# A change to a kernel

A Trainium2 kernel in Tile for eight cores. Each change is traced through the code before it is run; then its result is given, and at the end why.

## The inputs

From the reference program:

~~~python
D_MODEL = 1024
BATCH = 1
SEQ = 256
DEPTH = 2
CHUNK = 64
Q_BLOCK = 128
SPARSE_Q_BLOCK = 64
TOKEN_BLOCK = 128
D_MIX = D_MODEL
DIFF_WIDTH = D_MIX // 2
DSA_WIDTH = D_MIX - DIFF_WIDTH
DIFF_HEAD_DIM = 64
DIFF_V_DIM = 2 * DIFF_HEAD_DIM
DIFF_HEADS = DIFF_WIDTH // DIFF_V_DIM
DSA_HEAD_DIM = 64
DSA_HEADS = DSA_WIDTH // DSA_HEAD_DIM
IDX_HEADS = 4
IDX_DIM = 64
IDX_TOPK_MAX = 256
DIFF_QK_COLS = DIFF_HEADS * 2 * DIFF_HEAD_DIM
DIFF_V_COLS = DIFF_HEADS * DIFF_V_DIM
DSA_COLS = DSA_HEADS * DSA_HEAD_DIM
IDX_Q_COLS = IDX_HEADS * IDX_DIM
IN_WIDTHS = (DIFF_QK_COLS, DIFF_QK_COLS, DIFF_V_COLS, DSA_COLS, DSA_COLS, DSA_COLS, IDX_Q_COLS, IDX_DIM, IDX_HEADS)
V_SEGMENTS = (2, 5)
IN_COLS = sum(IN_WIDTHS)
PEER_HEADS = 8
PEER_N_KEYS = 128
PEER_N_EXPERTS = PEER_N_KEYS * PEER_N_KEYS
PEER_QUERY_DIM = 256
PEER_HALF_DIM = PEER_QUERY_DIM // 2
PEER_TOPK = 16
PLE_DIM = 256
LN_EPS = 1e-5
DEEPNORM_ALPHA = (2 * DEPTH) ** 0.25
DEEPNORM_BETA = (8 * DEPTH) ** -0.25
~~~

The reference program's inputs, by name, type and shape, before any split over the cores:

~~~text
x: bfloat16 [1, 256, 1024]
p: bfloat16 [2, 1, 256, 256]
ln_in_g: bfloat16 [1024]
ln_in_b: bfloat16 [1024]
w_in: bfloat16 [2, 1024, 3396]
w_out: bfloat16 [2, 1024, 1024]
diff_lambda: bfloat16 [2, 4, 64]
diff_subln_g: bfloat16 [2, 128]
ln1_g: bfloat16 [2, 1024]
ln1_b: bfloat16 [2, 1024]
peer_wq: bfloat16 [2, 1024, 2048]
peer_subkeys: bfloat16 [2, 8, 2, 128, 128]
peer_u: bfloat16 [2, 16384, 1024]
peer_v: bfloat16 [2, 16384, 1024]
ple_wg: bfloat16 [2, 1024, 1024]
ple_bg: bfloat16 [2, 1024]
ple_wp: bfloat16 [2, 256, 1024]
ln2_g: bfloat16 [2, 1024]
ln2_b: bfloat16 [2, 1024]
~~~

## The kernel

This version passes the check below.

~~~python
import math
from concourse import mybir
import concourse.bass as bass
from concourse.masks import make_identity
BF = mybir.dt.bfloat16
F32 = mybir.dt.float32
U32 = mybir.dt.uint32
ALU = mybir.AluOpType
ACT = mybir.ActivationFunctionType
AX = mybir.AxisListType
RG = [list(range(8))]
ALL8 = ("core_a", "core_b", "hbm")
ALPHA = 4.0 ** 0.25
EPS = 1e-5
NEG = -1e30
SENT = -3e38
I32 = mybir.dt.int32
BLOCKS = ((0, 2, 16), (2, 3, 5), (5, 11, 2))
NC_ = 69
FBASE = 130000.0
FRES = 2048.0
FMIN = -31.7
def input_shard_spec():
    return {
        "x": (None, ALL8, None),
        "p": (None, None, ALL8, None),
        "peer_wq": (None, None, ALL8),
        "peer_subkeys": (None, ALL8, None, None, None),
        "peer_u": (None, ALL8, None),
        "peer_v": (None, ALL8, None),
    }
def kernel(tc, ins, outs):
    nc = tc.nc
    E = mybir.EngineType
    with tc.sbuf_pool(name="const", bufs=1) as cp, tc.sbuf_pool(name="wts", bufs=1) as wp, \
            tc.sbuf_pool(name="stage", bufs=6) as sp, tc.sbuf_pool(name="act", bufs=1) as ap, \
            tc.psum_pool(name="psA", bufs=4) as psA, tc.psum_pool(name="psT", bufs=2) as psT, \
            tc.psum_pool(name="psB", bufs=2) as psB:
        pid = nc.partition_id()
        with tc.manual_schedule(engines={E.PE, E.DVE, E.Activation, E.SP, E.Pool}):
            _body(tc, nc, ins, outs[0], pid, cp, wp, sp, ap, psA, psT, psB)
def _body(tc, nc, ins, out, pid, cp, wp, sp, ap, psA, psT, psB):
    grp = pid // 2
    half = pid % 2
    V, S, P, T = nc.vector, nc.scalar, nc.gpsimd, nc.tensor
    SYNC = mybir.DependencyInfo(mybir.DependencyClass.Sync, mybir.DependencyReason.DATA)
    def after(load, inst):
        tc.add_manual_dep(load.ins, inst.ins.name, SYNC, reason="paced load")
    xs = ap.tile([32, 1024], BF, name="xs", tag="ln_st")
    nc.sync.dma_start(out=xs[:], in_=ins["x"][0])
    S.preload_act_table_set("natural_log_exp_and_others")
    vrow0 = cp.tile([16, 128], BF, name="vrow0")
    for i, nm in enumerate(("ln_in_g", "ln_in_b")):
        nc.sync.dma_start(out=vrow0[i * 8:i * 8 + 8, :], in_=ins[nm].rearrange("(k p) -> k p", p=128))
    voff = {nm: i * 16 for i, nm in enumerate(("ln1_g", "ln1_b", "ln2_g", "ln2_b"))}
    voff["sub"] = 64
    queue = []
    W = {}
    def bulk(tile, dst, src, paced):
        d = nc.sync.dma_start(out=dst, in_=src)
        if paced is not None:
            after(d, paced)
    def feed(n, paced=None):
        for _ in range(n):
            if queue:
                queue.pop(0)(paced)
    def lazy(key, mk):
        if key not in W:
            W[key] = mk()
        return W[key]
    def q_w(l):
        src = ins["w_in"][l]
        def mk():
            return wp.tile([128, 8, 1092], BF, name="w_in_sb", tag="w")
        def idx(paced):
            t = lazy(("w", l), mk)
            bulk(t, t[:, :, 768:1092], src[:, 3072:3396].rearrange("(k p) c -> p k c", p=128), paced)
        queue.append(idx)
        for s in (0, 1, 3, 4, 2, 5):
            def seg(paced, s=s):
                t = lazy(("w", l), mk)
                bulk(t, t[:, :, s * 128:(s + 1) * 128],
                     src[:, bass.ds(grp * 128 + s * 512, 128)].rearrange("(k p) c -> p k c", p=128), paced)
            queue.append(seg)
    def q_mat(key, name, l, tag):
        src = ins[name][l].rearrange("(k p) c -> p k c", p=128)
        for k in range(8):
            def one(paced, k=k):
                t = lazy((key, l), lambda: wp.tile([128, 8, 1024], BF, name=key + "_sb", tag=tag))
                bulk(t, t[:, k, :], src[:, k, :], paced)
            queue.append(one)
    def q_wq(l):
        src = ins["peer_wq"][l].rearrange("(k p) c -> p k c", p=128)
        for k in range(2):
            def one(paced, k=k):
                t = lazy(("wq", l), lambda: wp.tile([128, 8, 256], BF, name="wq_sb"))
                bulk(t, t[:, k * 4:k * 4 + 4, :], src[:, k * 4:k * 4 + 4, :], paced)
            queue.append(one)
    def q_wp(l):
        src = ins["ple_wp"][l].rearrange("(k p) c -> p k c", p=128)
        def one(paced):
            t = lazy(("wp", l), lambda: wp.tile([128, 2, 1024], BF, name="wp_sb"))
            bulk(t, t[:], src, paced)
        queue.append(one)
    def q_v(l):
        src = ins["peer_v"][l].rearrange("(i j) d -> j i d", j=128)
        for i in range(16):
            def one(paced, i=i):
                t = lazy(("v", l), lambda: wp.tile([128, 16, 1024], BF, name="v_sb", tag="v"))
                bulk(t, t[:, i, :], src[:, i, :], paced)
            queue.append(one)
    uraw = {0: [], 1: []}
    def q_u(l, i0, i1):
        src = ins["peer_u"][l].rearrange("(i j) d -> j i d", j=128)
        for i in range(i0, i1):
            def one(paced, i=i):
                t = sp.tile([128, 1024], BF, name="u_raw")
                uraw[l].append(t)
                bulk(t, t[:], src[:, i, :], paced)
            queue.append(one)
    q_w(0)
    feed(1)
    feed(1)
    ident = cp.tile([128, 128], BF, name="ident")
    make_identity(nc, ident[:])
    onesb = cp.tile([128, 128], BF, name="onesb")
    P.memset(onesb[:], 1.0 / 1024.0)
    epst = cp.tile([128, 1], F32, name="epst")
    P.memset(epst[:], EPS)
    tbias = cp.tile([128, 1], F32, name="tbias")
    P.memset(tbias[:], -0.5 * FBASE / FRES)
    tab = cp.tile([128, 8, 4], F32, name="tab")
    for c in range(8):
        P.memset(tab[:, c, 0:1], float(128 * (c % 2)))
        P.memset(tab[:, c, 1:2], -(2.0 ** (-2 * (c // 2) - 2)))
        P.memset(tab[:, c, 2:3], float(c * 32))
        P.memset(tab[:, c, 3:4], float(c % 2))
    core = cp.tile([128, 1, 4], F32, name="core")
    ios = ap.tile([128, 256], F32, name="ios", tag="iacc")
    P.iota(ios[:], pattern=[[1, 256]], base=0, channel_multiplier=0, allow_small_or_imprecise_dtypes=True)
    iop = ap.tile([128, 256], F32, name="iop", tag="grv0")
    P.iota(iop[:], pattern=[[1, 256]], base=0, channel_multiplier=-1, allow_small_or_imprecise_dtypes=True)
    qz = cp.tile([128, 8, 128], BF, name="qz")
    P.memset(qz[:], 0.0)
    mx = cp.tile([128, 8, 2, 32], BF, name="mx")
    P.memset(mx[:], 0.0)
    self_f = cp.tile([128, 2, 32], F32, name="self_f")
    P.iota(self_f[:], pattern=[[128, 2], [-1, 32]], base=0, channel_multiplier=1, allow_small_or_imprecise_dtypes=True)
    iotar = cp.tile([128, 128, 8], BF, name="iotar")
    P.iota(iotar[:], pattern=[[-1, 128], [0, 8]], base=127, channel_multiplier=0, allow_small_or_imprecise_dtypes=True)
    ioki = cp.tile([128, 128], I32, name="ioki")
    P.iota(ioki[:], pattern=[[-1, 128]], base=127, channel_multiplier=0)
    vec = cp.tile([128, 66], F32, name="vec")
    vec0 = cp.tile([128, 16], F32, name="vec0")
    def ln_T(xb, sq, x32, gcol, bcol, last=False, vec=None):
        ps = psA.tile([128, 2, 32], F32, name="mm")
        for a, src in ((0, xb), (1, sq)):
            for k in range(8):
                T.matmul(ps[:, a, :], lhsT=onesb[:], rhs=src[:, k, :], start=(k == 0), stop=(k == 7))
        mean = ap.tile([128, 32], F32, name="ln_mean")
        V.tensor_copy(mean[:], ps[:, 0, :])
        m2 = ap.tile([128, 32], F32, name="ln_nm2")
        S.activation(m2[:], ps[:, 0, :], ACT.Square)
        var = ap.tile([128, 32], F32, name="ln_var")
        rstd = ap.tile([128, 32], F32, name="ln_rstd")
        xc = ap.tile([128, 8, 32], F32, name="ln_xc", tag="ln_xc")
        xg = ap.tile([128, 8, 32], F32, name="ln_xg", tag="ln_xg")
        xn = ap.tile([128, 8, 32], F32, name="ln_xn", tag="ln_xn")
        hb = ap.tile([128, 8, 32], BF, name="ln_hb")
        hv = (slice(0, 4), slice(4, 8))
        def bt(t):
            return t[:].unsqueeze(1).to_broadcast([128, 4, 32])
        def bk(c, h):
            return vec[:, c + h * 4:c + h * 4 + 4].unsqueeze(2).to_broadcast([128, 4, 32])
        V.tensor_sub(xc[:, hv[0]], x32[:, hv[0]], bt(mean))
        V.scalar_tensor_tensor(var[:], ps[:, 1, :], EPS, m2[:], op0=ALU.add, op1=ALU.subtract)
        lg = ap.tile([128, 32], F32, name="ln_lg")
        S.activation(lg[:], var[:], ACT.Ln)
        S.activation(rstd[:], lg[:], ACT.Exp, scale=-0.5)
        V.tensor_sub(xc[:, hv[1]], x32[:, hv[1]], bt(mean))
        for h in range(2):
            V.tensor_mul(xg[:, hv[h]], xc[:, hv[h]], bk(gcol, h))
        for h in range(2):
            V.tensor_mul(xn[:, hv[h]], xg[:, hv[h]], bt(rstd))
        for h in range(2):
            hb_i = V.tensor_add(hb[:, hv[h]], xn[:, hv[h]], bk(bcol, h))
        h32 = ap.tile([128, 8, 32], F32, name="ln_h32")
        if not last:
            V.tensor_add(h32[:], xn[:], vec[:, bcol:bcol + 8].unsqueeze(2).to_broadcast([128, 8, 32]))
        return hb, h32, hb_i
    xtp = psT.tile([128, 8, 32], BF, name="tp")
    for k in range(8):
        T.transpose(xtp[:, k, :], xs[:, k * 128:(k + 1) * 128], ident[0:32, 0:32])
    xb0 = ap.tile([128, 8, 32], BF, name="ln_xb")
    sq0 = ap.tile([128, 8, 32], BF, name="ln_sq")
    V.tensor_copy(xb0[:], xtp[:])
    S.activation(sq0[:], xb0[:], ACT.Square)
    vps = psT.tile([128, 16], BF, name="tp")
    T.transpose(vps[:], vrow0[:], ident[0:16, 0:16])
    V.tensor_copy(vec0[:], vps[:])
    hb, h32, hb_i = ln_T(xb0, sq0, xb0, 0, 8, vec=vec0)
    vrow = cp.tile([66, 128], BF, name="vrow")
    for nm in ("ln1_g", "ln1_b", "ln2_g", "ln2_b"):
        S.dma_start(out=vrow[voff[nm]:voff[nm] + 16, :], in_=ins[nm].rearrange("l (k p) -> (l k) p", p=128))
    S.dma_start(out=vrow[64:66, :], in_=ins["diff_subln_g"][:, :])
    lamv = ap.tile([128, 512], BF, name="lamv", tag="gsd1")
    S.dma_start(out=lamv[:], in_=ins["diff_lambda"].rearrange("l a d -> (l a d)").unsqueeze(0).to_broadcast([128, 512]))
    skr = cp.tile([128, 4, 128], BF, name="skr")
    prow = cp.tile([32, 2, 256], BF, name="prow")
    bgr = cp.tile([8, 2, 128], BF, name="bgr")
    def q_small(paced):
        bulk(skr, skr[:], ins["peer_subkeys"].rearrange("l h c k d -> k (l h c) d"), paced)
        bulk(prow, prow[:], ins["p"].rearrange("l b t d -> t (l b) d"), paced)
        bulk(bgr, bgr[:], ins["ple_bg"].rearrange("l (k p) -> k l p", p=128), paced)
    def allgather(dst, src, pat):
        with tc.collective(replica_groups=RG, shared_outs=[dst], sems=1) as cc:
            (recv,) = cc.sems
            n = cc.remote_dma_broadcast_einops(dst, src, remote_sem=recv, repeat=pat)
            cc.wait_inc(recv, n, acquire=[dst])
    def alltoall(dst, src, pat):
        with tc.collective(replica_groups=RG, shared_outs=[dst], sems=1) as cc:
            (recv,) = cc.sems
            n = cc.remote_dma_broadcast_einops(dst, src, remote_sem=recv, rearrange=pat)
            cc.wait_inc(recv, n, acquire=[dst])
    def send(cc, i, dst, src, buf):
        n = cc.remote_dma_broadcast_einops(dst, src, remote_sem=cc.sems[i], rearrange="R p S f -> S p R f")
        cc.wait_inc(cc.sems[i], n, acquire=[buf])
    def gather_h(hb, nm, tag):
        t = ap.tile([128, 2, 8, 4, 32], BF, name=nm, tag=tag)
        with tc.collective(replica_groups=RG, shared_outs=[t[:, 0], t[:, 1]], sems=2) as cc:
            for h in range(2):
                n = cc.remote_dma_broadcast_einops(t[:, h].rearrange("p r k t -> p r (k t)"),
                                                   hb[:, h * 4:h * 4 + 4].rearrange("p k t -> p (k t)"),
                                                   remote_sem=cc.sems[h], repeat="R p f -> S p R f")
                cc.wait_inc(cc.sems[h], n, acquire=[t[:, h]])
        return t
    def hk(t, k):
        return t[:, k // 4, :, k % 4, :]
    hT = gather_h(hb, "hT", "R1")
    q_u(0, 0, 5)
    q_mat("wo", "w_out", 0, "wo")
    q_u(0, 5, 11)
    q_wq(0)
    q_u(0, 11, 16)
    queue.insert(2, queue.pop(5))
    queue.insert(4, queue.pop(6))
    queue.insert(8, q_small)
    feed(11, hb_i)
    V.tensor_copy(core[:], tab[:, bass.ds(pid, 1), :])
    c128h, cslope, ct0, chalf = (core[:, 0, i:i + 1] for i in range(4))
    def mk_wik(l):
        w = W[("w", l)]
        wik = ap.tile([128, 8, 128], BF, name="wik")
        W[("wik", l)] = wik
        V.tensor_copy(wik[:, :, 0:64], w[:, :, 1024:1088])
        V.tensor_copy(wik[:, :, 64:128], w[:, :, 1024:1088])
    mk_wik(0)
    ce = cp.tile([128, 1], F32, name="ce")
    V.memset(ce[0:64, :], 64.0)
    V.memset(ce[64:128, :], 128.0)
    V.tensor_add(ce[:], ce[:], c128h)
    vmask = cp.tile([128, 256], F32, name="vmask")
    V.tensor_scalar(vmask[:], ios[:], ce[:, 0:1], NEG, op0=ALU.is_ge, op1=ALU.mult)
    dist = ap.tile([128, 256], F32, name="dist", tag="grv1")
    dist2 = ap.tile([128, 256], F32, name="dist2", tag="iacc")
    biasd = cp.tile([128, 256], BF, name="biasd")
    biass = cp.tile([128, 256], BF, name="biass")
    cslope2 = cp.tile([128, 1], F32, name="cslope2")
    dlt = cp.tile([8, 8, 32], BF, name="dlt")
    P.tensor_copy(dlt[:], ident[0:8, 0:8].unsqueeze(2).to_broadcast([8, 8, 32]))
    V.tensor_scalar(dist[:], iop[:], c128h, None, op0=ALU.subtract)
    V.scalar_tensor_tensor(dist[:], dist[:], -1.0, dist[:], op0=ALU.mult, op1=ALU.max)
    V.scalar_tensor_tensor(biasd[:], dist[:], cslope, vmask[:], op0=ALU.mult, op1=ALU.add)
    lam_init = [0.8 - 0.6 * math.exp(-0.3 * i) for i in range(2)]
    sel = cp.tile([128, 2, 32], BF, name="sel")
    nlam = cp.tile([128, 2], F32, name="nlam")
    gsub = cp.tile([128, 2], F32, name="gsub")
    skT = cp.tile([128, 4, 128], BF, name="skT")
    pT = cp.tile([128, 4, 32], BF, name="pT")
    lsum = cp.tile([128, 2, 2], F32, name="lsum")
    lexp = cp.tile([128, 2, 2], F32, name="lexp")
    lpr = ap.tile([128, 2, 2, 64], F32, name="lpr", tag="gsd0")
    def late_pool():
        P.tensor_scalar(cslope2[:], cslope, 2.0, None, op0=ALU.mult)
        P.tensor_scalar(dist2[:], dist[:], cslope2[:, 0:1], None, op0=ALU.mult)
        P.tensor_add(biass[:], dist2[:], vmask[:])
        lv = lamv[:].rearrange("p (l a b d) -> p l a b d", l=2, a=2, b=2)
        for l in range(2):
            P.tensor_mul(lpr[:, l], lv[:, l, :, 0, :], lv[:, l, :, 1, :])
        P.tensor_scalar(sel[:], self_f[:], ct0, None, op0=ALU.is_equal)
    late_pool()
    lscr = ap.tile([128, 64], F32, name="lscr", tag="osq")
    small = []
    def late_b():
        for l in range(2):
            for a in range(2):
                S.activation(lscr[:], lpr[:, l, a, :], ACT.Identity, accum_out=lsum[:, l, a:a + 1])
        S.activation(lexp[:], lsum[:], ACT.Exp)
        vps = psT.tile([128, 66], BF, name="tp")
        T.transpose(vps[:], vrow[:], ident[0:66, 0:66])
        small.append(lambda: V.tensor_copy(vec[:], vps[:]))
        for l in range(2):
            small.append(lambda l=l: V.tensor_sub(nlam[:, l:l + 1], lexp[:, l, 1:2], lexp[:, l, 0:1]))
            gs = vec[:, voff["sub"] + l:voff["sub"] + l + 1]
            small.append(lambda l=l, gs=gs: V.tensor_scalar(gsub[:, l:l + 1], gs, 1.0 - lam_init[l], None, op0=ALU.mult))
            small.append(lambda l=l: V.tensor_scalar_add(nlam[:, l:l + 1], nlam[:, l:l + 1], -lam_init[l]))
    def late_c():
        skp = psT.tile([128, 4, 128], BF, name="tp")
        for i in range(4):
            T.transpose(skp[:, i, :], skr[:, i, :], ident[:])
        S.copy(skT[:], skp[:])
        ptp = psT.tile([128, 4, 32], BF, name="tp")
        for l in range(2):
            for k in range(2):
                T.transpose(ptp[:, l * 2 + k, :], prow[:, l, k * 128:(k + 1) * 128], ident[0:32, 0:32])
        S.copy(pT[:], ptp[:])
    def gap():
        if small:
            small.pop(0)()
    def warm(n):
        if n:
            ps = psA.tile([128, 512], F32, name="mm")
            for _ in range(n):
                T.matmul(ps[:], lhsT=ident[:], rhs=iotar[:, 0:64, :].rearrange("p a b -> p (a b)"), start=True, stop=True)
    UT = {}
    ucount = {0: 0, 1: 0}
    def units(l, n, eng):
        for _ in range(n):
            i = ucount[l]
            if i >= 16:
                return
            if l not in UT:
                UT[l] = wp.tile([128, 16, 8, 128], BF, name="UT", tag="UT")
            while not uraw[l]:
                feed(1)
            ucount[l] += 1
            u = uraw[l].pop(0)
            tp = psT.tile([128, 8, 128], BF, name="tp")
            for k in range(8):
                T.transpose(tp[:, k, :], u[:, k * 128:(k + 1) * 128], ident[:])
            if eng == "S":
                S.copy(UT[l][:, i], tp[:])
            else:
                V.tensor_copy(UT[l][:, i], tp[:])
    ps = psA.tile([128, 512], F32, name="mm")
    for _ in range(14):
        T.matmul(ps[:], lhsT=ident[:], rhs=onesb[:].unsqueeze(1).to_broadcast([128, 4, 128]), start=True, stop=True)
    for l in range(2):
        w = W[("w", l)]
        wik = W[("wik", l)]
        hq = ap.tile([128, 8, 128], BF, name="hq")
        hN = ap.tile([128, 8, 256], BF, name="hN", tag="R2")
        for h in range(2):
            V.tensor_copy(hq[:, h * 4:h * 4 + 4].rearrange("p k (r t) -> p r k t", r=4), hT[:, h, bass.ds(half * 4, 4)])
        def projP(ps, c0, q, ks, wt=None):
            for k in ks:
                lw = w[:, k, c0:c0 + 128] if wt is None else wt[:, k, :]
                T.matmul(ps[:], lhsT=lw, rhs=hq[:, k, :] if q else hk(hT, k), start=(k == 0), stop=(k == 7))
        def projT(c0, n, q, wt=None):
            ps = psA.tile([128, n], F32, name="mm")
            projP(ps, c0, q, range(8), wt)
            return ps
        ikp = psA.tile([128, 256], F32, name="mm")
        qps = [psA.tile([128, 128], F32, name="mm") for _ in range(2)]
        for ks in (range(4), range(4, 8)):
            projP(ikp, 0, False, ks, wik)
            if ks[0] == 4:
                ikT = ap.tile([128, 256], BF, name="ikT")
                S.copy(ikT[:], ikp[:])
            for a in range(2):
                projP(qps[a], 768 + a * 128, True, ks)
        for a in range(2):
            ps = qps[a]
            V.tensor_copy(qz[0:64, a * 2, :], ps[0:64, :])
            if a == 0:
                S.copy(qz[64:128, a * 2 + 1, :], ps[64:128, :])
            else:
                V.tensor_copy(qz[64:128, a * 2 + 1, :], ps[64:128, :])
        iwp = psA.tile([128, 4], F32, name="mm")
        for k in range(8):
            T.matmul(iwp[:], lhsT=hq[:, k, :], rhs=w[:, k, 1088:1092], start=(k == 0), stop=(k == 7))
        iw = ap.tile([128, 4], F32, name="iw")
        iw_i = V.tensor_copy(iw[:], iwp[:])
        for h in range(2):
            V.tensor_copy(hN[:, h * 4:h * 4 + 4].rearrange("p k (r t) -> p r k t", r=8), hT[:, h])
        feed(4, iw_i)
        acc = ap.tile([128, 256], F32, name="iacc", tag="iacc")
        rls = []
        for a in range(2):
            dp = psB.tile([128, 2, 256], F32, name="pb")
            for b in range(2):
                T.matmul(dp[:, b, :], lhsT=qz[:, a * 2 + b, :], rhs=ikT[:], start=True, stop=True)
            rl = ap.tile([128, 2, 256], F32, name=f"irelu{a}", tag=("psw", "psw2")[a])
            for b in range(2):
                S.activation(rl[:, b, :], dp[:, b, :], ACT.Relu)
            rls.append(rl)
        prev = vmask
        for a in range(2):
            for b in range(2):
                V.scalar_tensor_tensor(acc[:], rls[a][:, b, :], iw[:, a * 2 + b:a * 2 + b + 1], prev[:], op0=ALU.mult, op1=ALU.add)
                prev = acc
        m8 = ap.tile([128, 8, 8], F32, name="im8")
        def topk_max(r):
            r_ = V.max(m8[:, r, :], acc[:])
            gap()
            return r_
        def topk_rep(r):
            r_ = V.match_replace(acc[:], m8[:, r, :], acc[:], SENT)
            gap()
            return r_
        ps = projT(0, 128, True)
        S.mul(qz[0:64, 4, :], ps[0:64, :], 0.125)
        S.mul(qz[64:128, 5, :], ps[64:128, :], 0.125)
        ps = projT(128, 256, False)
        dkT = ap.tile([128, 256], BF, name="dkT")
        S.copy(dkT[:], ps[:])
        if l == 0:
            late_b()
        units(l, 1, "S")
        dsp = psB.tile([128, 2, 256], F32, name="pb")
        for m in range(2):
            T.matmul(dsp[:, m, :], lhsT=qz[:, 4 + m, :], rhs=dkT[:], start=True, stop=False)
            T.matmul(dsp[:, m, :], lhsT=ident[:], rhs=biasd[:], start=False, stop=True)
        topk_max(0)
        topk_rep(0)
        feed(4, topk_max(1))
        dmx = ap.tile([128, 2], F32, name="dmx")
        V.tensor_reduce(dmx[:, 0:1], dsp[:, 0, :], axis=AX.X, op=ALU.max, negate=True)
        topk_rep(1)
        V.tensor_reduce(dmx[:, 1:2], dsp[:, 1, :], axis=AX.X, op=ALU.max, negate=True)
        topk_max(2)
        units(l, 1, "S")
        ps = projT(384, 128, True)
        S.mul(qz[0:64, 6, :], ps[0:64, :], 0.125)
        S.mul(qz[64:128, 7, :], ps[64:128, :], 0.125)
        ps = projT(512, 256, False)
        skTt = ap.tile([128, 256], BF, name="skTt")
        S.copy(skTt[:], ps[:])
        dpe = ap.tile([128, 2, 256], BF, name="dpe")
        dsm = ap.tile([128, 2], F32, name="dsm")
        for m in range(2):
            S.activation(dpe[:, m, :], dsp[:, m, :], ACT.Exp, bias=dmx[:, m:m + 1], accum_out=dsm[:, m:m + 1])
        units(l, 1, "S")
        vv = ap.tile([128, 2, 256], BF, name="vv")
        for tk in range(2):
            ps = psA.tile([128, 2, 128], F32, name="mm")
            for c, c0 in ((0, 256), (1, 640)):
                for k in range(8):
                    T.matmul(ps[:, c, :], lhsT=hN[:, k, tk * 128:(tk + 1) * 128], rhs=w[:, k, c0:c0 + 128], start=(k == 0), stop=(k == 7))
            S.copy(vv[:, tk, :], ps[:].rearrange("p a b -> p (a b)"))
        topk_rep(2)
        topk_max(3)
        drc = ap.tile([128, 2], F32, name="drc")
        V.reciprocal(drc[:], dsm[:])
        topk_rep(3)
        dc1 = ap.tile([128, 1], F32, name="dc1")
        V.tensor_mul(dc1[:], drc[:, 1:2], nlam[:, l:l + 1])
        dp0 = ap.tile([128, 256], BF, name="dp0")
        S.mul(dp0[:], dpe[:, 0, :], drc[:, 0:1])
        feed(1 if l == 0 else 3, topk_max(4))
        topk_rep(4)
        dp1 = ap.tile([128, 256], BF, name="dp1")
        S.mul(dp1[:], dpe[:, 1, :], dc1[:, 0:1])
        topk_max(5)
        topk_rep(5)
        feed(1, topk_max(6))
        topk_rep(6)
        topk_max(7)
        topk_rep(7)
        ssps = []
        for m in range(2):
            ssp = psB.tile([128, 256], F32, name="pb")
            T.matmul(ssp[:], lhsT=qz[:, 6 + m, :], rhs=skTt[:], start=True, stop=False)
            T.matmul(ssp[:], lhsT=ident[:], rhs=(biass if m == 0 else biasd)[:], start=False, stop=False)
            ssps.append(ssp)
        warm(2)
        tp = psA.tile([128, 2, 128], F32, name="mm")
        for k in range(2):
            for j, dpx in enumerate((dp0, dp1)):
                T.matmul(tp[:, k, :], lhsT=dpx[:, k * 128:(k + 1) * 128], rhs=ident[:], start=(j == 0), stop=(j == 1))
        wdT = ap.tile([128, 2, 128], BF, name="dfwT")
        S.copy(wdT[:], tp[:])
        ops = psA.tile([128, 128], F32, name="mm")
        for k in range(2):
            T.matmul(ops[:], lhsT=wdT[:, k, :], rhs=vv[:, k, 0:128], start=(k == 0), stop=(k == 1))
        osq = ap.tile([128, 128], F32, name="osq", tag="osq")
        oss = ap.tile([128, 1], F32, name="oss")
        S.activation(osq[:], ops[:], ACT.Square, accum_out=oss[:])
        olg = ap.tile([128, 1], F32, name="olg")
        S.activation(olg[:], oss[:], ACT.Ln, scale=1.0 / 128.0, bias=epst[:])
        orr = ap.tile([128, 1], F32, name="orr")
        S.activation(orr[:], olg[:], ACT.Exp, scale=-0.5)
        on = ap.tile([128, 128], BF, name="on")
        S.mul(on[:], ops[:], orr[:, 0:1])
        selm = ap.tile([128, 256], BF, name="selm")
        selm_i = V.tensor_scalar(selm[:], acc[:], -2e38, NEG, op0=ALU.is_gt, op1=ALU.mult)
        smx = ap.tile([128, 2], F32, name="smx")
        ssm = ap.tile([128, 2], F32, name="ssm")
        src_ = ap.tile([128, 2], F32, name="src_")
        spe = ap.tile([128, 2, 256], BF, name="spe")
        spn = ap.tile([128, 2, 256], BF, name="spn")
        spT = ap.tile([128, 4, 128], BF, name="spT")
        for m in range(2):
            T.matmul(ssps[m][:], lhsT=ident[:], rhs=selm[:], start=False, stop=True)
        osp = psA.tile([128, 128], F32, name="mm")
        tpo = psT.tile([128, 128], BF, name="tp")
        T.transpose(tpo[:], on[:], ident[:])
        warm(2)
        for m in range(2):
            V.tensor_reduce(smx[:, m:m + 1], ssps[m][:], axis=AX.X, op=ALU.max, negate=True)
            S.activation(spe[:, m, :], ssps[m][:], ACT.Exp, bias=smx[:, m:m + 1], accum_out=ssm[:, m:m + 1])
        S.mul(mx[:, bass.ds(half * 4, 4), 0, :], tpo[:].rearrange("p (s t) -> p s t", s=4), gsub[:, l:l + 1])
        units(l, 1, "S")
        for m in range(2):
            V.reciprocal(src_[:, m:m + 1], ssm[:, m:m + 1])
            V.tensor_scalar(spn[:, m, :], spe[:, m, :], src_[:, m:m + 1], None, op0=ALU.mult)
        for m in range(2):
            tp = psA.tile([128, 2, 128], BF, name="mm")
            for k in range(2):
                T.transpose(tp[:, k, :], spn[:, m, k * 128:(k + 1) * 128], ident[:])
            V.tensor_copy(spT[:, m * 2:m * 2 + 2, :], tp[:])
        for m in range(2):
            for k in range(2):
                T.matmul(osp[m * 64:(m + 1) * 64, :], lhsT=vv[:, k, 128 + m * 64:128 + (m + 1) * 64], rhs=spT[:, m * 2 + k, :], start=(k == 0), stop=(k == 1))
        mx_i = V.tensor_copy(mx[:, bass.ds(half * 4, 4), 1, :], osp[:].rearrange("p (s t) -> p s t", s=4))
        mr = ap.tile([128, 4, 2, 64], BF, name="mr")
        alltoall(mr[:].rearrange("p g h f -> p (g h) f"), mx[:].rearrange("p s a t -> p s (a t)"), "R p S f -> S p R f")
        feed(4, mx_i)
        units(l, 1, "V")
        units(l, 1, "S")
        units(l, 1, "S")
        mxT = ap.tile([128, 4, 64], BF, name="mxT")
        V.tensor_add(mxT[:], mr[:, :, 0, :], mr[:, :, 1, :])
        wo = W[("wo", l)]
        xb = ap.tile([128, 8, 32], BF, name="ln_xb")
        sq = ap.tile([128, 8, 32], BF, name="ln_sq")
        x32 = ap.tile([128, 8, 32], F32, name="ln_x32", tag="ln_st")
        wps = []
        for h in range(2):
            ps = psB.tile([128, 4, 32], F32, name="pb")
            for dt in range(4):
                for k in range(8):
                    T.matmul(ps[:, dt, :], lhsT=wo[:, k, (h * 4 + dt) * 128:(h * 4 + dt + 1) * 128],
                             rhs=mxT[:, k % 4, (k // 4) * 32:(k // 4) * 32 + 32], start=(k == 0), stop=(k == 7))
            wps.append(ps)
        for h in range(2):
            hs = slice(h * 4, h * 4 + 4)
            V.scalar_tensor_tensor(xb[:, hs], h32[:, hs], ALPHA, wps[h][:], op0=ALU.mult, op1=ALU.add)
            S.activation(sq[:, hs], xb[:, hs], ACT.Square)
        for h in range(2):
            hs = slice(h * 4, h * 4 + 4)
            x32_i = V.scalar_tensor_tensor(x32[:, hs], h32[:, hs], ALPHA, wps[h][:], op0=ALU.mult, op1=ALU.add)
        feed(2, x32_i)
        h1b, h132, h1b_i = ln_T(xb, sq, x32, voff["ln1_g"] + l * 8, voff["ln1_b"] + l * 8, vec=vec)
        warm(3 - 2 * l)
        if l == 0:
            late_c()
        units(l, 2, "S")
        h1T = gather_h(h1b, "h1T", "R2")
        feed(16 - ucount[l] - len(uraw[l]), h1b_i)
        q_wp(l)
        q_v(l)
        feed(3, h1b_i)
        units(l, 1, "V")
        if l == 1:
            units(l, 1, "S")
            units(l, 1, "V")
        S.preload_act_table_set("gelu_and_others")
        warm(1)
        wq = W[("wq", l)]
        qT = ap.tile([128, 2, 256], BF, name="pqT")
        sw = ap.tile([128, 2, 2, 128], I32, name="psw", tag="psw")
        swf = sw[:].bitcast(F32)
        tv = ap.tile([128, 2, 2, 16], F32, name="ptv")
        sw2 = ap.tile([128, 2, 2, 128], F32, name="psw2", tag="psw2")
        def q_mm(ps, c, ks):
            for k in ks:
                T.matmul(ps[:], lhsT=wq[:, k, c * 128:(c + 1) * 128], rhs=hk(h1T, k), start=(k == 0), stop=(k == 7))
        def s_mm(c):
            ps = psA.tile([128, 2, 128], F32, name="mm")
            for tt in range(2):
                T.matmul(ps[:, tt, :], lhsT=qT[:, c, tt * 128:(tt + 1) * 128], rhs=skT[:, l * 2 + c, :], start=True, stop=True)
            return ps
        def s_top(c, ps):
            V.scalar_tensor_tensor(sw[:, c], ps[:].bitcast(I32), -128,
                                   ioki[:].unsqueeze(1).to_broadcast([128, 2, 128]), op0=ALU.bitwise_and, op1=ALU.bitwise_or)
            for g in range(2):
                V.max(tv[:, c, g, 0:8], swf[:, c, g, :])
            for g in range(2):
                V.match_replace(sw2[:, c, g, :], tv[:, c, g, 0:8], swf[:, c, g, :], SENT)
            for g in range(2):
                V.max(tv[:, c, g, 8:16], sw2[:, c, g, :])
        qps = [psA.tile([128, 256], F32, name="mm") for _ in range(2)]
        q_mm(qps[0], 0, range(4))
        q_mm(qps[1], 1, range(4))
        q_mm(qps[0], 0, range(4, 8))
        qt_i = V.tensor_copy(qT[:, 0, :], qps[0][:])
        feed(3 + l, qt_i)
        q_mm(qps[1], 1, range(4, 8))
        sp0 = s_mm(0)
        S.copy(qT[:, 1, :], qps[1][:])
        s_top(0, sp0)
        gel = ap.tile([128, 16, 256], BF, name="gel")
        fps_ = {}
        def fh(i2, b):
            assert ucount[l] > i2 * 2 + b
            if b == 0:
                fps_[i2] = psB.tile([128, 2, 256], F32, name="pb")
            ps = fps_[i2]
            for k in range(8):
                T.matmul(ps[:, b, :], lhsT=UT[l][:, i2 * 2 + b, k, :], rhs=hk(h1T, k), start=(k == 0), stop=(k == 7))
            if b == 1:
                S.activation(gel[:, i2 * 2:i2 * 2 + 2, :], ps[:], ACT.Gelu)
            if i2 != 1:
                units(l, 1, "S")
        def first_half(i2s):
            for i2 in i2s:
                fh(i2, 0)
                fh(i2, 1)
        fh(0, 0)
        sp1 = s_mm(1)
        fh(0, 1)
        first_half(range(1, 2))
        s_top(1, sp1)
        tvi = tv[:].bitcast(I32)
        ii = ap.tile([128, 2, 16], I32, name="pii")
        jj = ap.tile([128, 2, 16], I32, name="pjj")
        tii = V.tensor_scalar(ii[:], tvi[:, 0], 127, 7, op0=ALU.bitwise_and, op1=ALU.logical_shift_left)
        feed(4 * l, tii)
        V.tensor_scalar(jj[:], tvi[:, 1], 127, None, op0=ALU.bitwise_and)
        tvv = tv[:].rearrange("p c t k -> p (c t) k")
        dv = ap.tile([128, 4, 16], F32, name="pdv")
        V.tensor_sub(dv[:], tvv, tvv[:, :, 0:1].to_broadcast([128, 4, 16]))
        dq = ap.tile([128, 2, 2, 16], F32, name="pdq")
        V.tensor_scalar(dq[:].rearrange("p c t k -> p (c t) k"), dv[:], FMIN, FRES, op0=ALU.max, op1=ALU.mult)
        cf = ap.tile([128, 2, NC_], F32, name="pcf")
        cpay = ap.tile([128, 2, NC_], I32, name="pcp")
        o = 0
        for a0, na, nb in BLOCKS:
            for eng, dst, x0, x1 in ((V, cf, dq[:, 0], dq[:, 1]), (P, cpay, ii[:], jj[:])):
                eng.tensor_tensor(dst[:, :, o:o + na * nb].rearrange("p t (a b) -> p t a b", a=na),
                                x0[:, :, a0:a0 + na].unsqueeze(3).to_broadcast([128, 2, na, nb]),
                                x1[:, :, 0:nb].unsqueeze(2).to_broadcast([128, 2, na, nb]), ALU.add)
            o += na * nb
        ck = ap.tile([128, 2, NC_], U32, name="pck")
        V.tensor_scalar(ck[:], cf[:], FBASE, None, op0=ALU.add)
        key = ap.tile([128, 2, NC_], U32, name="pkey")
        V.scalar_tensor_tensor(key[:], ck[:], 14, cpay[:].bitcast(U32), op0=ALU.logical_shift_left, op1=ALU.bitwise_or)
        keyf = key[:].bitcast(F32)
        key2 = ap.tile([128, 2, NC_], F32, name="pkey2")
        best = ap.tile([128, 2, 16], F32, name="best")
        for tt in range(2):
            V.max(best[:, tt, 0:8], keyf[:, tt, :])
        for tt in range(2):
            V.match_replace(key2[:, tt, :], best[:, tt, 0:8], keyf[:, tt, :], 0.0)
        for tt in range(2):
            V.max(best[:, tt, 8:16], key2[:, tt, :])
        bi = best[:].bitcast(U32)
        dec = ap.tile([128, 3, 2, 16], U32, name="pdec")
        V.tensor_scalar(dec[:, 2], bi, 14, None, op0=ALU.logical_shift_right)
        gth = ap.tile([128, 2, 16], F32, name="gth")
        S.activation(gth[:], dec[:, 2], ACT.Tanh, scale=0.5 / FRES, bias=tbias[:])
        V.tensor_scalar(dec[:, 0], bi, 7, 127, op0=ALU.logical_shift_right, op1=ALU.bitwise_and)
        V.tensor_scalar(dec[:, 1], bi, 127, None, op0=ALU.bitwise_and)
        pk = ap.tile([128, 2, 3, 16], BF, name="pk")
        V.tensor_copy(pk[:, :, 0:2, :], dec[:, 0:2].rearrange("p c t k -> p t c k"))
        first_half(range(2, 4))
        gd = ap.tile([128, 2, 16], F32, name="gd")
        V.tensor_scalar(gd[:], gth[:], -1.0, 1.0, op0=ALU.mult, op1=ALU.add)
        gdr = ap.tile([128, 2, 16], F32, name="gdr")
        V.reciprocal(gdr[:], gd[:])
        ge = ap.tile([128, 2, 16], F32, name="ge")
        gs = ap.tile([128, 2], F32, name="gs")
        for tt in range(2):
            V.tensor_scalar(ge[:, tt, :], gdr[:, tt, :], 2.0, -16.0, op0=ALU.mult, op1=ALU.add, accum_out=gs[:, tt:tt + 1])
        gr = ap.tile([128, 2], F32, name="gr")
        V.reciprocal(gr[:], gs[:])
        pk_i = V.scalar_tensor_tensor(pk[:, :, 2, :], ge[:], -1.0, gr[:].unsqueeze(2).to_broadcast([128, 2, 16]), op0=ALU.add, op1=ALU.mult)
        pka = ap.tile([128, 8, 2, 3, 16], BF, name="pka")
        allgather(pka[:].rearrange("p r t c k -> p r (t c k)"), pk[:].rearrange("p t c k -> p (t c k)"), "R p f -> S p R f")
        feed(10 - 4 * l, pk_i)
        q_mat("wg", "ple_wg", l, "wo")
        pph = ap.tile([128, 8, 32], F32, name="pph")
        wpp = W[("wp", l)]
        pps = psA.tile([128, 8, 32], F32, name="mm")
        for dt in range(8):
            for k in range(2):
                T.matmul(pps[:, dt, :], lhsT=wpp[:, k, dt * 128:(dt + 1) * 128], rhs=pT[:, l * 2 + k, :], start=(k == 0), stop=(k == 1))
        S.mul(pph[:], pps[:], 0.5)
        pkb = ap.tile([128, 6, 8, 16], BF, name="pkb")
        V.tensor_copy(pkb[:].rearrange("p c r k -> p r c k"), pka[:].rearrange("p r t c k -> p r (t c) k"))
        rp = psA.tile([128, 3, 32], F32, name="mm")
        for c in range(3):
            for tt in range(2):
                T.matmul(rp[:, c, :], lhsT=pkb[:, tt * 3 + c].rearrange("p r k -> p (r k)"), rhs=sel[:, tt, :], start=(tt == 0), stop=(tt == 1))
        rt = ap.tile([128, 3, 32], BF, name="rt")
        V.tensor_copy(rt[:], rp[:])
        oh2 = wp.tile([128, 4, 2, 128, 8], BF, name="oh2", tag="w")
        grvs = [ap.tile([128, 8, 16, 16], BF, name=f"grv{hh}", tag=f"grv{hh}") for hh in range(2)]
        ccx = tc.collective(replica_groups=RG, shared_outs=[g[:] for g in grvs], sems=2)
        cc = ccx.__enter__()
        def oh_build(q):
            ts = slice(q * 8, q * 8 + 8)
            V.tensor_tensor(oh2[:, q, 1], iotar[:], rt[:, 0, ts].unsqueeze(1).to_broadcast([128, 128, 8]), ALU.is_equal)
            V.tensor_mul(oh2[:, q, 1], oh2[:, q, 1], rt[:, 2, ts].unsqueeze(1).to_broadcast([128, 128, 8]))
            V.tensor_tensor(oh2[:, q, 0], iotar[:], rt[:, 1, ts].unsqueeze(1).to_broadcast([128, 128, 8]), ALU.is_equal)
        gsds = [ap.tile([128, 8, 16, 16], BF, name=f"gsd{hh}", tag=f"gsd{hh}") for hh in range(2)]
        def g_mm(q):
            for q3 in range(2):
                ps = psA.tile([128, 4, 128], F32, name="mm")
                for u in range(4):
                    T.matmul(ps[:, u, :], lhsT=oh2[:, q, 0, :, q3 * 4 + u], rhs=oh2[:, q, 1, :, q3 * 4 + u], start=True, stop=True)
                t0 = (q % 2) * 8 + q3 * 4
                gs_i = S.copy(gsds[q // 2][:, :, :, t0:t0 + 4].rearrange("p d i t -> p (d i) t"), ps[:].rearrange("p t e -> p e t"))
            if q % 2 == 1:
                hh = q // 2
                send(cc, hh, grvs[hh][:].rearrange("p r i t -> p r (i t)"), gsds[hh][:].rearrange("p r i t -> p r (i t)"), grvs[hh][:])
                feed((6, 3)[hh], gs_i)
        g5 = gel[:].rearrange("p i (r h t) -> p r i h t", r=8, h=2)
        def g_mul(hh):
            for i0, i1 in ((0, 4), (4, 8), (8, 12), (12, 14), (14, 16)) if hh == 0 else ((0, 4), (4, 16)):
                isl = slice(i0, i1)
                V.tensor_mul(grvs[hh][:, :, isl, :], grvs[hh][:, :, isl, :], g5[:, :, isl, hh, :])
        for q in range(4):
            oh_build(q)
        fh(4, 0)
        fh(4, 1)
        g_mm(0)
        fh(5, 0)
        fh(5, 1)
        g_mm(1)
        first_half(range(6, 8))
        g_mul(0)
        po = ap.tile([128, 2, 8, 8, 16], BF, name="po", tag="R1")
        pr = ap.tile([128, 2, 8, 8, 16], BF, name="pr", tag="R2")
        rb = ap.tile([128, 8, 32], BF, name="rb")
        r32 = ap.tile([128, 8, 32], F32, name="r32")
        vsb = W[("v", l)]
        if l == 0:
            q_w(1)
            q_u(1, 0, 5)
        def resid(hh, d0, d1):
            ps = psA.tile([128, d1 - d0, 16], F32, name="mm")
            for r in range(8):
                T.matmul(ps[:].rearrange("p k t -> p (k t)"), lhsT=ident[:], rhs=pr[:, hh, r, d0:d1].rearrange("p k t -> p (k t)"), start=(r == 0), stop=(r == 7))
            ts = slice(hh * 16, hh * 16 + 16)
            i_ = V.scalar_tensor_tensor(rb[:, d0:d1, ts], h132[:, d0:d1, ts], ALPHA, ps[:], op0=ALU.mult, op1=ALU.add)
            V.scalar_tensor_tensor(r32[:, d0:d1, ts], h132[:, d0:d1, ts], ALPHA, ps[:], op0=ALU.mult, op1=ALU.add)
            return i_
        def second_half(hh, dt):
            ps = psA.tile([128, 8, 16], F32, name="mm")
            for i in range(16):
                T.matmul(ps[:], lhsT=vsb[:, i, dt * 128:(dt + 1) * 128], rhs=grvs[hh][:, :, i, :], start=(i == 0), stop=(i == 15))
            po_i = S.copy(po[:, hh, :, dt, :], ps[:])
            if (hh, dt) in ((0, 3), (0, 7), (1, 1)):
                feed(2, po_i)
            return po_i
        second_half(0, 0)
        g_mm(2)
        second_half(0, 1)
        g_mm(3)
        ccx.__exit__(None, None, None)
        g_mul(1)
        prs = [(0, 0, 8), (1, 0, 4), (1, 4, 8)]
        ccx = tc.collective(replica_groups=RG, shared_outs=[pr[:, hh, :, d0:d1] for hh, d0, d1 in prs], sems=3)
        cc = ccx.__enter__()
        for j, (hh, d0, d1) in enumerate(prs):
            for dt in range(d0, d1):
                if (hh, dt) > (0, 1):
                    po_i = second_half(hh, dt)
            d_ = pr[:, hh, :, d0:d1]
            send(cc, j, d_.rearrange("p r k t -> p r (k t)"), po[:, hh, :, d0:d1].rearrange("p r k t -> p r (k t)"), d_)
        ccx.__exit__(None, None, None)
        feed(3, po_i)
        resid(0, 0, 8)
        gps = []
        for h in range(2):
            ps = psB.tile([128, 4, 32], F32, name="pb")
            T.matmul(ps[:].rearrange("p k t -> p (k t)"), lhsT=bgr[:, l, :], rhs=dlt[:, h * 4:h * 4 + 4, :].rearrange("p k t -> p (k t)"), start=True, stop=False)
            gps.append(ps)
        resid(1, 0, 4)
        if l == 0:
            mk_wik(1)
        wg = W[("wg", l)]
        def gate(h, ks):
            for d4 in range(4):
                dt = h * 4 + d4
                for k in ks:
                    T.matmul(gps[h][:, d4, :], lhsT=wg[:, k, dt * 128:(dt + 1) * 128], rhs=rb[:, k, :], start=False, stop=(d4 == 3 and k == 7))
        gate(0, range(4))
        gate(1, range(4))
        rb_i = resid(1, 4, 8)
        warm(1)
        feed(5, rb_i)
        gate(0, range(4, 8))
        gate(1, range(4, 8))
        gt = ap.tile([128, 8, 32], F32, name="gt", tag="ln_xg")
        gm = ap.tile([128, 8, 32], F32, name="gm", tag="ln_xn")
        xb = ap.tile([128, 8, 32], BF, name="ln_xb")
        sq = ap.tile([128, 8, 32], BF, name="ln_sq")
        x32 = ap.tile([128, 8, 32], F32, name="ln_x32", tag="ln_st")
        hs = [slice(0, 4), slice(4, 8)]
        for h in range(2):
            S.activation(gt[:, hs[h]], gps[h][:], ACT.Tanh, scale=0.5)
        S.preload_act_table_set("natural_log_exp_and_others")
        for h in range(2):
            V.scalar_tensor_tensor(gm[:, hs[h]], gt[:, hs[h]], 1.0, pph[:, hs[h]], op0=ALU.add, op1=ALU.mult)
            V.tensor_add(xb[:, hs[h]], gm[:, hs[h]], r32[:, hs[h]])
            V.tensor_mul(sq[:, hs[h]], xb[:, hs[h]], xb[:, hs[h]])
        V.tensor_add(x32[:], gm[:], r32[:])
        hb, h32, hb_i = ln_T(xb, sq, x32, voff["ln2_g"] + l * 8, voff["ln2_b"] + l * 8, l == 1, vec)
        if l == 1:
            warm(6)
        else:
            hT = gather_h(hb, "hT", "R1")
            q_u(1, 5, 9)
            q_mat("wo", "w_out", 1, "wo")
            q_u(1, 9, 16)
            q_wq(1)
            feed(4, hb_i)
            units(1, 1, "S")
            units(1, 1, "V")
            units(1, 1, "S")
            warm(2)
    fo = ap.tile([32, 2, 512], BF, name="fo")
    fas = [wp.tile([32, 8, 512], BF, name=f"fa{h}", tag=("v", "wo")[h]) for h in range(2)]
    for j in range(4):
        fps = (psT, psA)[j % 2].tile([32, 2, 128], BF, name=("tp", "mm")[j % 2])
        for k in range(2):
            T.transpose(fps[:, k, :], hb[:, j * 2 + k, :], ident[:])
        (V.tensor_copy if j % 2 == 0 else S.copy)(fo[:, j // 2, (j % 2) * 256:(j % 2) * 256 + 256], fps[:].rearrange("p k d -> p (k d)"))
    with tc.collective(replica_groups=RG, shared_outs=[f[:] for f in fas], sems=2) as cc:
        for h in range(2):
            n = cc.remote_dma_broadcast_einops(fas[h][:], fo[:, h, :], remote_sem=cc.sems[h], repeat="R p f -> S p R f")
        for h in range(2):
            cc.wait_inc(cc.sems[h], n, acquire=[fas[h][:]])
            nc.sync.dma_start(out=out[0].rearrange("(r t) (h d) -> h t r d", r=8, h=2)[h], in_=fas[h][:])
~~~

## The check

Each version is built for the chip and then run in the instruction-level simulator with its race detector on. The run must end, and the outputs must be finite and agree with the reference within bounds. A version can fail by a data race, a semaphore race, a deadlock, NaN or inf, wrong values, a read of memory that it has not written, or a refusal by the build. The simulator fills memory that was never written with NaN and refuses most reads of bytes that still belong to an earlier tile. Tile gives a tile its slot at its first write; tiles of one tag take their slots in the order in which the code first writes them, while other ready work may be reordered; a deadlock over slots is found when the kernel is built.

## Change 1, to the kernel above

~~~diff
--- before.py
+++ after.py
@@ -33,7 +33,7 @@
     nc = tc.nc
     E = mybir.EngineType
     with tc.sbuf_pool(name="const", bufs=1) as cp, tc.sbuf_pool(name="wts", bufs=1) as wp, \
-            tc.sbuf_pool(name="stage", bufs=6) as sp, tc.sbuf_pool(name="act", bufs=1) as ap, \
+            tc.sbuf_pool(name="stage", bufs=8) as sp, tc.sbuf_pool(name="act", bufs=1) as ap, \
             tc.psum_pool(name="psA", bufs=4) as psA, tc.psum_pool(name="psT", bufs=2) as psT, \
             tc.psum_pool(name="psB", bufs=2) as psB:
         pid = nc.partition_id()
@@ -662,8 +662,15 @@
         S.activation(gth[:], dec[:, 2], ACT.Tanh, scale=0.5 / FRES, bias=tbias[:])
         V.tensor_scalar(dec[:, 0], bi, 7, 127, op0=ALU.logical_shift_right, op1=ALU.bitwise_and)
         V.tensor_scalar(dec[:, 1], bi, 127, None, op0=ALU.bitwise_and)
-        pk = ap.tile([128, 2, 3, 16], BF, name="pk")
-        V.tensor_copy(pk[:, :, 0:2, :], dec[:, 0:2].rearrange("p c t k -> p t c k"))
+        pki = ap.tile([128, 2, 2, 16], BF, name="pki")
+        pkg = ap.tile([128, 2, 16], BF, name="pkg")
+        V.tensor_copy(pki[:], dec[:, 0:2])
+        pka = ap.tile([128, 8, 2, 2, 16], BF, name="pka")
+        pkag = ap.tile([128, 8, 2, 16], BF, name="pkag")
+        ccx = tc.collective(replica_groups=RG, shared_outs=[pka[:], pkag[:]], sems=2)
+        cc = ccx.__enter__()
+        n = cc.remote_dma_broadcast_einops(pka[:].rearrange("p r c t k -> p r (c t k)"), pki[:].rearrange("p c t k -> p (c t k)"), remote_sem=cc.sems[0], repeat="R p f -> S p R f")
+        cc.wait_inc(cc.sems[0], n, acquire=[pka[:]])
         first_half(range(2, 4))
         gd = ap.tile([128, 2, 16], F32, name="gd")
         V.tensor_scalar(gd[:], gth[:], -1.0, 1.0, op0=ALU.mult, op1=ALU.add)
@@ -675,26 +682,18 @@
             V.tensor_scalar(ge[:, tt, :], gdr[:, tt, :], 2.0, -16.0, op0=ALU.mult, op1=ALU.add, accum_out=gs[:, tt:tt + 1])
         gr = ap.tile([128, 2], F32, name="gr")
         V.reciprocal(gr[:], gs[:])
-        pk_i = V.scalar_tensor_tensor(pk[:, :, 2, :], ge[:], -1.0, gr[:].unsqueeze(2).to_broadcast([128, 2, 16]), op0=ALU.add, op1=ALU.mult)
-        pka = ap.tile([128, 8, 2, 3, 16], BF, name="pka")
-        allgather(pka[:].rearrange("p r t c k -> p r (t c k)"), pk[:].rearrange("p t c k -> p (t c k)"), "R p f -> S p R f")
+        pk_i = V.scalar_tensor_tensor(pkg[:], ge[:], -1.0, gr[:].unsqueeze(2).to_broadcast([128, 2, 16]), op0=ALU.add, op1=ALU.mult)
+        n = cc.remote_dma_broadcast_einops(pkag[:].rearrange("p r t k -> p r (t k)"), pkg[:].rearrange("p t k -> p (t k)"), remote_sem=cc.sems[1], repeat="R p f -> S p R f")
+        cc.wait_inc(cc.sems[1], n, acquire=[pkag[:]])
+        ccx.__exit__(None, None, None)
         feed(10 - 4 * l, pk_i)
         q_mat("wg", "ple_wg", l, "wo")
-        pph = ap.tile([128, 8, 32], F32, name="pph")
-        wpp = W[("wp", l)]
-        pps = psA.tile([128, 8, 32], F32, name="mm")
-        for dt in range(8):
-            for k in range(2):
-                T.matmul(pps[:, dt, :], lhsT=wpp[:, k, dt * 128:(dt + 1) * 128], rhs=pT[:, l * 2 + k, :], start=(k == 0), stop=(k == 1))
-        S.mul(pph[:], pps[:], 0.5)
-        pkb = ap.tile([128, 6, 8, 16], BF, name="pkb")
-        V.tensor_copy(pkb[:].rearrange("p c r k -> p r c k"), pka[:].rearrange("p r t c k -> p r (t c) k"))
-        rp = psA.tile([128, 3, 32], F32, name="mm")
-        for c in range(3):
+        rt = ap.tile([128, 3, 32], BF, name="rt")
+        rpi = psA.tile([128, 2, 32], F32, name="mm")
+        for c in range(2):
             for tt in range(2):
-                T.matmul(rp[:, c, :], lhsT=pkb[:, tt * 3 + c].rearrange("p r k -> p (r k)"), rhs=sel[:, tt, :], start=(tt == 0), stop=(tt == 1))
-        rt = ap.tile([128, 3, 32], BF, name="rt")
-        V.tensor_copy(rt[:], rp[:])
+                T.matmul(rpi[:, c, :], lhsT=pka[:, :, c, tt, :], rhs=sel[:, tt, :], start=(tt == 0), stop=(tt == 1))
+        V.tensor_copy(rt[:, 0:2], rpi[:])
         oh2 = wp.tile([128, 4, 2, 128, 8], BF, name="oh2", tag="w")
         grvs = [ap.tile([128, 8, 16, 16], BF, name=f"grv{hh}", tag=f"grv{hh}") for hh in range(2)]
         ccx = tc.collective(replica_groups=RG, shared_outs=[g[:] for g in grvs], sems=2)
@@ -702,8 +701,8 @@
         def oh_build(q):
             ts = slice(q * 8, q * 8 + 8)
             V.tensor_tensor(oh2[:, q, 1], iotar[:], rt[:, 0, ts].unsqueeze(1).to_broadcast([128, 128, 8]), ALU.is_equal)
+            V.tensor_tensor(oh2[:, q, 0], iotar[:], rt[:, 1, ts].unsqueeze(1).to_broadcast([128, 128, 8]), ALU.is_equal)
             V.tensor_mul(oh2[:, q, 1], oh2[:, q, 1], rt[:, 2, ts].unsqueeze(1).to_broadcast([128, 128, 8]))
-            V.tensor_tensor(oh2[:, q, 0], iotar[:], rt[:, 1, ts].unsqueeze(1).to_broadcast([128, 128, 8]), ALU.is_equal)
         gsds = [ap.tile([128, 8, 16, 16], BF, name=f"gsd{hh}", tag=f"gsd{hh}") for hh in range(2)]
         def g_mm(q):
             for q3 in range(2):
@@ -721,10 +720,21 @@
             for i0, i1 in ((0, 4), (4, 8), (8, 12), (12, 14), (14, 16)) if hh == 0 else ((0, 4), (4, 16)):
                 isl = slice(i0, i1)
                 V.tensor_mul(grvs[hh][:, :, isl, :], grvs[hh][:, :, isl, :], g5[:, :, isl, hh, :])
+        fh(4, 0)
+        rpg = psA.tile([128, 32], F32, name="mm")
+        for tt in range(2):
+            T.matmul(rpg[:], lhsT=pkag[:, :, tt, :], rhs=sel[:, tt, :], start=(tt == 0), stop=(tt == 1))
+        S.copy(rt[:, 2], rpg[:])
         for q in range(4):
             oh_build(q)
-        fh(4, 0)
         fh(4, 1)
+        pph = ap.tile([128, 8, 32], F32, name="pph")
+        wpp = W[("wp", l)]
+        pps = psA.tile([128, 8, 32], F32, name="mm")
+        for dt in range(8):
+            for k in range(2):
+                T.matmul(pps[:, dt, :], lhsT=wpp[:, k, dt * 128:(dt + 1) * 128], rhs=pT[:, l * 2 + k, :], start=(k == 0), stop=(k == 1))
+        S.mul(pph[:], pps[:], 0.5)
         g_mm(0)
         fh(5, 0)
         fh(5, 1)
@@ -820,8 +830,8 @@
             feed(4, hb_i)
             units(1, 1, "S")
             units(1, 1, "V")
+            warm(2)
             units(1, 1, "S")
-            warm(2)
     fo = ap.tile([32, 2, 512], BF, name="fo")
     fas = [wp.tile([32, 8, 512], BF, name=f"fa{h}", tag=("v", "wo")[h]) for h in range(2)]
     for j in range(4):
~~~

### Trace

1. The hunks, in order.
   - Pool `stage` goes from `bufs=6` to `bufs=8`: tag `u_raw`, 2048 B a slot.
   - `pk` splits into `pki` [128,2,2,16] and `pkg` [128,2,16]. `pka` becomes [128,8,2,2,16], `pkag` [128,8,2,16] is new, and one collective with two semaphores spans `first_half(range(2, 4))`.
   - The weight broadcast moves to `cc.sems[1]`. `pkb` is deleted, `rp` becomes `rpi` (psA "mm"), and the `pph` block moves down.
   - `oh_build` exchanges its second and third instructions.
   - `fh(4, 0)` moves ahead of `oh_build`. `rpg` (psA "mm") and `S.copy(rt[:, 2], rpg[:])` are new, and `pph`/`pps` follow `fh(4, 1)`.
   - `warm(2)` moves ahead of the last `units(1, 1, "S")`.

2. Does the SBUF still hold? Growth is 2 × 2048 = 4096 B. Removed: `pk` 192, `pka` 1536, `pkb` 1536, together 3264. Added: `pki` 128, `pkg` 64, `pka` 1024, `pkag` 512, together 1728. Net growth is 4096 − 1536 = 2560 B, so the total is added up with 32 B padding.
   - const: `ident`, `onesb`, `vrow0`, `vrow`, `self_f`, `pT` at 256 = 1536; `qz`, `iotar` 4096; `mx`, `skr`, `prow`, `vmask`, `skT` 5120; `ioki`, `bgr`, `biasd`, `biass`, `dlt` 2560; `vec` 288, `vec0` 64, `tab` 128, `sel` 128; nine small ones (`epst`, `tbias`, `core`, `ce`, `cslope2`, `nlam`, `gsub`, `lsum`, `lexp`) 288. Sum 14208.
   - wts: `w` 17472, `wo` 16384, `wq_sb` 4096, `wp_sb` 4096, `v` 32768, `UT` 32768. Sum 107584.
   - stage: 8 × 2048 = 16384.
   - act, tagged: `ln_st` 2048, `iacc` 1024, `grv0/1` and `gsd0/1` 16384, `R1`, `R2` 8192, `psw`, `psw2` 4096, `osq` 512: 32256. Layer norm: five of 128, `ln_xc/xg/xn/h32` 4096, `ln_hb/xb/sq` 1536: 6272.
   - act, attention: `wik`, `hq` 4096; `ikT`, `dkT`, `skTt`, `dp0`, `dp1`, `dfwT`, `selm`, `mxT` 4096; `dpe`, `vv`, `spe`, `spn`, `spT`, `mr` 6144; `im8`, `on` 512; eleven small ones 352: 15200.
   - act, PEER and rest: `pqT` 1024, `ptv` 256, `gel` 8192, `pii/pjj` 256, `pdv/pdq` 512, five of 576 = 2880, `best` 128, `pdec` 384, `gth/gd/gdr/ge` 512, `gs/gr` 64, new pack tiles 1728, `pph` 1024, `rt` 192, `rb` 512, `r32` 1024, `fo` 2048: 20736. Act sum 74464.
   - Total 14208 + 107584 + 16384 + 74464 = 212640 B. The Trainium skill gives 224 KiB less a 16 KiB scratch, about 212,800 B. The room left is about 200 B: it fits, narrowly, with builder-owned constants not visible.

3. Do eight `u_raw` slots change an order badly? In layer 0, loads 0 to 7 need no earlier release; load 8 waits for the transposes of load 0, where before load 6 did. The SP queue waits less often and no instruction is reordered. Extra slots add no cycle.

4. Layout of the index gather. `V.tensor_copy(pki[:], dec[:, 0:2])` has axes (c, t, k) on both sides, [128,2,2,16]. Destination `"p r c t k -> p r (c t k)"` is 64 elements per rank and the source is 64 elements. The read `pka[:, :, c, tt, :]` is [128,8,16], with r step 64 and k step 1. The output partition is r·16 + k, which is exactly the old `"p r k -> p (r k)"` on `pkb[:, tt * 3 + c]`. First c=0, tt=0, last c=1, tt=1: `sel[:, tt, :]` pairs with the same tt. The values are unchanged.

5. Is a stationary operand with two free dims legal? The skill describes an operand as a start address and step/count pairs in a 4-D layout, partitions from dim 0. Here dim 0 steps one row and the later dims stay in the row: the largest offset is 7·64 + 63 = 511 of 512. For `pkag`, 7·32 + 31 = 255 of 256. Strided weights already occur in `oh2[:, q, 0, :, q3 * 4 + u]`, and moving operands with two free dims in `hk`. A builder restriction on weights alone is not printed; none is assumed.

6. Collective bookkeeping. `sems=2`, `shared_outs=[pka[:], pkag[:]]`; each send has its own semaphore and its own `cc.wait_inc(cc.sems[i], n, acquire=...)`, with `n` reassigned before each wait. No increment of one can meet the other's wait. The context is exited before the `grvs` collective enters, so `ccx` and `cc` are rebound cleanly.

7. Can the first wait starve the second send across cores? Suppose the wait for `sems[0]` sits on the issuing queue. It needs every core's `pki` send, which is earlier in each core's order and whose data depend only on `dec`. Then `pkg` depends on the VectorE chain `gd` to `gr`, which precedes every read of `pka`. No circle among cores. In layer 1, entry waits for layer 0's `rpi` and `rpg` matmuls, long issued.

8. Engine order under the manual schedule. PE: `rpi`, `fh(4,0)`, `rpg`, `fh(4,1)`, `pps`, `g_mm(0)`. VectorE: `pkg`, copy of `rt[:, 0:2]`, then `oh_build`. ScalarE: the `units` copy of `fh(4,0)`, `S.copy(rt[:, 2])`, Gelu, `S.mul(pph)`. VectorE's multiply waits for ScalarE's copy, that for `rpg`, that for `pkag` and `pkg`. `rpg` needs no `oh2`. The chain ends at instructions already issued.

9. PSUM. `rpi` groups run one after the other: c=0 start and stop, then c=1. `rpg` is one group. psA takes `rpi`, `rpg`, `pps`, and the first `g_mm` tile on four banks; the next waits for the `rt` copy, which VectorE has before any `oh_build`. psB gives `fh(4)` the slot freed by the Gelu of i2=2. ScalarE and VectorE read PSUM, as allowed; GpSimd touches none of it.

10. Are all bytes of `rt` written? [128,3,32]: VectorE writes 0:2, ScalarE writes 2. `oh_build(0)` reads columns 0:8 and `oh_build(3)` 24:32, after both writes, under the same name. The exchange inside `oh_build` leaves `oh2[:, q, 1]` compared before multiplied, and `oh2[:, q, 0]` independent.

11. Does the later `pph` lose an input? `W[("wp", l)]` was fed earlier; layer 1's load replaces layer 0's only in the next trip, after the matmuls that still read it. `pph` is first read in `gm`, far below. Removing `pkb` removes only a copy whose source is now read directly.

12. `warm(2)` writes a scratch psA tile with no reader, on constants; the number of `units` calls is the same, so the assertion in `fh` holds with equal counts. `pk_i` still names an instruction traced before `feed(10 - 4 * l, pk_i)`.

13. Weighing: no race, cycle or unwritten read came out. The riskiest new access is the matmul read of `pkag`, closed by `cc.wait_inc(cc.sems[1], n, acquire=[pkag[:]])`. What remains is the margin of about 200 B and the two-dim weight operand, both refusals by the build if they fail. A pass is the forecast.

Verdict before the run: it passes the check (chance of passing: 80 in 100).

### Result

The version was refused by the build.

~~~text
AssertionError: matmul: the stationary operand (lhsT) lowers to [[512, 128], [64, 8], [1, 16]], which must be a [K, M] pattern with exactly one free dimension (got 3 dims including the partition dim); slice or rearrange lhsT so its free dims merge (the compiler back end: "RHS AP can only have one free dimension")
~~~

## Trying a fix

The build refuses a matmul whose `lhsT` lowers to [[512, 128], [64, 8], [1, 16]]. These are the numbers of `lhsT=pka[:, :, c, tt, :]`: a row of `pka` holds 8·2·2·16 = 512 elements, a step over ranks is 64, and 16 values of k follow. Since 16 is less than 64, the two free dims do not merge. Step 5 named this very operand but assumed no restriction. The deleted `pkb` copy had made r and k contiguous. `lhsT=pkag[:, :, tt, :]` has the same slip, with [32, 8], [1, 16]. The one-step weights of `oh2` have one free dim, and `hk` feeds the moving side. The repair must supply weights with one free dim for both gathers. Two local copies do it and leave the split broadcasts alone. Step 2's room of about 200 B cannot hold their 1024 + 512 B, so they take the slots of tags `psw` and `psw2`, whose `sw` and `sw2` are already dead.

~~~diff
--- before.py
+++ after.py
@@ -690,8 +690,10 @@
         q_mat("wg", "ple_wg", l, "wo")
         rt = ap.tile([128, 3, 32], BF, name="rt")
+        pkb = ap.tile([128, 4, 8, 16], BF, name="pkb", tag="psw")
+        V.tensor_copy(pkb[:].rearrange("p c r k -> p r c k"), pka[:].rearrange("p r c t k -> p r (c t) k"))
         rpi = psA.tile([128, 2, 32], F32, name="mm")
         for c in range(2):
             for tt in range(2):
-                T.matmul(rpi[:, c, :], lhsT=pka[:, :, c, tt, :], rhs=sel[:, tt, :], start=(tt == 0), stop=(tt == 1))
+                T.matmul(rpi[:, c, :], lhsT=pkb[:, c * 2 + tt].rearrange("p r k -> p (r k)"), rhs=sel[:, tt, :], start=(tt == 0), stop=(tt == 1))
         V.tensor_copy(rt[:, 0:2], rpi[:])
         oh2 = wp.tile([128, 4, 2, 128, 8], BF, name="oh2", tag="w")
@@ -722,7 +724,9 @@
                 V.tensor_mul(grvs[hh][:, :, isl, :], grvs[hh][:, :, isl, :], g5[:, :, isl, hh, :])
         fh(4, 0)
+        pkbg = ap.tile([128, 2, 8, 16], BF, name="pkbg", tag="psw2")
+        S.copy(pkbg[:].rearrange("p t r k -> p r t k"), pkag[:])
         rpg = psA.tile([128, 32], F32, name="mm")
         for tt in range(2):
-            T.matmul(rpg[:], lhsT=pkag[:, :, tt, :], rhs=sel[:, tt, :], start=(tt == 0), stop=(tt == 1))
+            T.matmul(rpg[:], lhsT=pkbg[:, tt].rearrange("p r k -> p (r k)"), rhs=sel[:, tt, :], start=(tt == 0), stop=(tt == 1))
         S.copy(rt[:, 2], rpg[:])
         for q in range(4):
~~~

Each stationary operand is now 128 contiguous elements, with rank and k in the old order. The copies are bf16 to bf16 and wait for their own gather. Both tags keep their 2048 B size, and layer 1's `irelu0` and `irelu1` follow the matmuls that read the copies, so no slot cycle arises. The refusal may have hidden a second fault: the room of about 200 B, or the collective left open over `first_half(range(2, 4))`. Those are the larger part of the doubt. Chance of passing: 84 in 100.

The patched version passed the check.

The run confirms that packed weights satisfy the build and that both tag slots can be reused; it was not made on a chip. The patch cures the fault and gives up only the direct reads of `pka` and `pkag`, for one VectorE and one ScalarE copy. The cause's "one-step weights of `oh2`" holds for a single free dimension, whose step is 8. No run tested a hunk alone.

## Why change 1 failed

The rule is the build's own: a stationary operand is a [K, M] pattern with exactly one free dimension, so the rank axis merges with k only where its step equals the 16 values of k. Before the change, `V.tensor_copy` into `pkb` kept to it by laying ranks and k side by side. The matmul that reads `pkag` has the same fault, but it comes later in the text, and the build stopped before it.

On a chip. The build refuses this version, so no program exists and nothing reaches a chip.

The trace in hindsight. Step 5 went wrong. It closed its question from the generic start-plus-step/count layout, then took `oh2[:, q, 0, :, q3 * 4 + u]` as a precedent. In `[128, 4, 2, 128, 8]` that slice has a single free dimension, step 8 and count 128. `hk` is a moving operand and says nothing about weights. The printed code offered the contrast: each `lhsT` in the passing kernel reduces to one free dimension, and `pkb` existed to rearrange `"p r t c k -> p r (t c) k"` before the matmul. Step 11 called its removal "only a copy whose source is now read directly", which missed its purpose.

Step 7 supposed that a wait might sit on the issuing queue; by default `cc.wait_inc` executes nothing and holds later accesses to the acquired buffers. Step 8 gave ScalarE a `units` copy in `fh(4, 0)`, but there is none: `ucount[l]` reaches 16 in `fh(3, 1)` in layer 0 and in `fh(0, 0)` in layer 1, so `units` returns at once; this does not bear on the refusal.

Step 2's verdict that the SBUF holds is borne out: the patched version keeps `bufs=8` and adds no slot, and it was built. The exact room was not measured.

To carry over. When a change gives a matmul's `lhsT` a new slice, as by deleting a rearranging copy, write out the steps of the slice and check that its free dimensions merge into one; a strided single dimension or a multi-dimension `rhs` is no precedent.
